# A change to a kernel

A Trainium2 kernel in raw Bass. Each change is traced through the code before it is run; then its result is given, and at the end why.

## The inputs

From the reference program:

~~~python
D_MODEL = 1024
BATCH = 1
SEQ = 512
DEPTH = 2
MEM_LEN = 256
D_POOL = D_MODEL // 2
POOL_WINDOWS = (2, 4, 8, 16)
N_POOL_GROUPS = len(POOL_WINDOWS)
POOL_GROUP_DIM = D_POOL // N_POOL_GROUPS
D_SG = D_MODEL // 2
N_SG_HEADS = 4
SG_HEAD_DIM = D_SG // N_SG_HEADS
CHUNK = 128
D_CONV = D_MODEL
CONV_WIDTH = 3
N_XHEADS = 4
XHEAD_DIM = D_MODEL // N_XHEADS
N_GROUPS = 4
EXPERTS_PER_GROUP = 8
N_EXPERTS = N_GROUPS * EXPERTS_PER_GROUP
TOP_K_INNER = 2
D_EXPERT = 512
DISPATCH_BLOCK = 128
N_EVEN = (DEPTH + 1) // 2
N_ODD = DEPTH // 2
ALPHA = (2.0 * DEPTH) ** 0.25
BETA = (8.0 * DEPTH) ** -0.25
LN_EPS = 1e-5
kernel_name = "hybrid_pool_sgate_shortconv_hmoe_deepnorm"
_drawn_inputs = setup_inputs
def setup_inputs(seed: int = 0) -> dict:
    key = jax.random.key(seed)
    ks = iter(jax.random.split(key, 40))
    f32 = jnp.float32
    D = D_MODEL
    def nrm(shape, scale):
        return jax.random.normal(next(ks), shape, f32) * scale
    d_in_even = D_POOL + 2 * D_SG
    return {
        "x": nrm((BATCH, SEQ, D), 1.0),
        "mem": nrm((BATCH, MEM_LEN, D), 1.0),
        "w_in_even": nrm((N_EVEN, D, d_in_even), D ** -0.5),
        "w_pool": nrm((N_EVEN, N_POOL_GROUPS, POOL_GROUP_DIM, POOL_GROUP_DIM), POOL_GROUP_DIM ** -0.5),
        "pool_scale": 1.0 + nrm((N_EVEN, D_POOL), 0.1),
        "ln_v_g": 1.0 + nrm((N_EVEN, D_SG), 0.02),
        "ln_v_b": nrm((N_EVEN, D_SG), 0.02),
        "w_spatial": nrm((N_EVEN, N_SG_HEADS, CHUNK, CHUNK), CHUNK ** -0.5),
        "b_spatial": 1.0 + nrm((N_EVEN, N_SG_HEADS, CHUNK), 0.1),
        "w_out_even": nrm((N_EVEN, D_POOL + D_SG, D), (D_POOL + D_SG) ** -0.5 * BETA),
        "w_in_odd": nrm((N_ODD, D, 3 * D_CONV), D ** -0.5),
        "conv_w": nrm((N_ODD, D_CONV, CONV_WIDTH), CONV_WIDTH ** -0.5),
        "conv_b": nrm((N_ODD, D_CONV), 0.02),
        "w_out_odd": nrm((N_ODD, D_CONV, D), D_CONV ** -0.5 * BETA),
        "wq_x": nrm((DEPTH, D, D), D ** -0.5),
        "wk_x": nrm((DEPTH, D, D), D ** -0.5),
        "wv_x": nrm((DEPTH, D, D), D ** -0.5 * BETA),
        "wo_x": nrm((DEPTH, D, D), D ** -0.5 * BETA),
        "ln_g": 1.0 + nrm((DEPTH, 3, D), 0.02),
        "ln_b": nrm((DEPTH, 3, D), 0.02),
        "wr_group": nrm((DEPTH, D, N_GROUPS), D ** -0.5),
        "br_group": nrm((DEPTH, N_GROUPS), 0.01),
        "wr_expert": nrm((DEPTH, N_GROUPS, D, EXPERTS_PER_GROUP), D ** -0.5),
        "br_expert": nrm((DEPTH, N_GROUPS, EXPERTS_PER_GROUP), 0.01),
        "w1": nrm((DEPTH, N_EXPERTS, D, D_EXPERT), D ** -0.5),
        "w3": nrm((DEPTH, N_EXPERTS, D, D_EXPERT), D ** -0.5),
        "w2": nrm((DEPTH, N_EXPERTS, D_EXPERT, D), D_EXPERT ** -0.5 * BETA),
    }
def setup_inputs(seed=0):
    import zlib
    import numpy as np
    out = dict(_drawn_inputs(seed))
    spreads = {}
    factors = {'ln_v_g': 24.374,
     'ln_v_b': 22.972,
     'conv_b': 5.206,
     'br_group': 47.615,
     'br_expert': 7.54,
     'b_spatial': 3.417}
    for name, (base, spread) in spreads.items():
        noise = np.random.default_rng([zlib.crc32(name.encode()), seed]).standard_normal(out[name].shape)
        drawn = base * np.exp(spread * noise) if base else spread * noise
        out[name] = __import__('jax').numpy.asarray(drawn.astype(out[name].dtype))
    for name, factor in factors.items():
        out[name] = (out[name] * factor).astype(out[name].dtype)
    return out
~~~

## The kernel

This version passes the check below. Parts that the changes do not touch are left out, as marked.

~~~python
from contextlib import ExitStack
import concourse.bass as bass
from concourse import mybir
F32, F32R, I32 = mybir.dt.float32, mybir.dt.float32r, mybir.dt.int32
ALU, ACT, AX = mybir.AluOpType, mybir.ActivationFunctionType, mybir.AxisListType
P = 128
D = 1024
KD = D // P
S = 512
TT = S // P
MEM = 256
MT = MEM // P
HALF = 512
SG_HEADS = 4
HEADS, HEAD_DIM = 4, 256
WINDOWS = (2, 4, 8, 16)
PAD = max(WINDOWS)
GROUPS, PER_GROUP = 4, 8
EXPERTS = GROUPS * PER_GROUP
# ... lines 20 to 25 left out
SLOTS = 64
PAIRS = EXPERTS // 2
MORE_BLOCKS = 2 * S // SLOTS
# ... lines 29 to 32 left out
RING = 6
RAW = 2
SPLIT_HALVES = 2
BANKS = 8
PAIR_TILES = 6
# ... lines 38 to 44 stand in the diff
def schedule():
    jobs, stream = {}, []
    count = [0]
    def job(*name):
        jobs[name] = count[0]
        count[0] += 1
        return jobs[name]
    def tile(kind, what, l, c, *last):
        stream.append((kind, (what, l, c), jobs.get(last)))
# ... lines 54 to 70 left out
    def xt_jobs(site, ts):
        for t in ts:
            for g in range(2):
                job("xt", site, t, g)
# ... lines 75 to 85 stand in the diff
            for g in range(4):
                job("pool_y", g)
# ... lines 88 to 129 left out
            v_tile(1, 0)
            first_pair(l, (2, 3))
# ... lines 132 to 142 stand in the diff
        for t in range(TT):
            for c in range(2):
                job("sum", l, t, c)
        if l + 1 < DEPTH:
            xt_jobs(3 * l + 3, range(TT))
    return jobs, stream
def place_tiles(jobs, stream):
    uses, release = [0] * RING, [None] * RING
    tile_slots, splits, moe_uses = {}, {}, {}
    raws = 0
    for kind, name, last in stream:
        if kind in ("split", "whole"):
            slot = raws % RAW
            raws += 1
            free = release[slot]
            if kind == "split":
                number = len(splits)
# ... lines 160 to 165 left out
        elif kind == "moe":
            l, j = name[1:]
            slot = TILE_SLOT[j]
            moe_uses.setdefault(l, {})[slot] = uses[slot]
            free = release[slot]
        elif kind == "ahead":
            tile_slots[name] = (None, None, ("filled", last))
            continue
# ... lines 174 to 180 stand in the diff
        tile_slots[name] = (slot, uses[slot], free)
    return tile_slots, splits, moe_uses
def count_highs():
    done, total = {}, 0
    for l in range(DEPTH):
        for step, n in ((("xt", 3 * l), 2 * TT), (("mix", l), TT if l else KD), (("mem", l), 0 if l else 1), (("xt", 3 * l + 1), 2 * TT), (("o", l), KD)):
# ... lines 187 to 189 left out
class Signals:
    def __init__(self, landed, filled, drained, gathered, silu, index_ready, stored, pool_step,
                 job0, slot_uses, ahead, runs, pair0, pairs):
        self.landed, self.filled, self.drained = landed, filled, drained
        self.gathered, self.silu, self.index_ready, self.stored = gathered, silu, index_ready, stored
        self.pool_step = pool_step
        self.ahead = ahead
        self.job0, self.slot_uses, self.pair0, self.pairs = job0, slot_uses, pair0, pairs
        self.rounds = pairs // 2
        self.runs = runs
# ... lines 200 to 204 left out
    def bank(self, j):
        return (self.job0 + j) % BANKS
    def wait_filled(self, eng, j, p, before=0):
        eng.wait_ge(self.filled[self.bank(j)], (self.job0 + j) // BANKS + 1 - before + p)
    def wait_drained(self, eng, j, p, before=0):
        eng.wait_ge(self.drained[self.bank(j)], (self.job0 + j) // BANKS + 1 - before + p)
def trunk(nc, x, mem, w_in_even, w_pool, pool_scale, ln_v_g, ln_v_b, w_spatial, b_spatial,
          w_out_even, w_in_odd, conv_w, conv_b, w_out_odd, wq_x, wk_x, wv_x, wo_x,
          ln_g, ln_b, wr_group, br_group, wr_expert, br_expert, w1, w3, w2, out):
    jobs, stream = schedule()
    tile_slots, splits, moe_uses = place_tiles(jobs, stream)
    highs_done = count_highs()
    with ExitStack() as ctx:
        def sb(name, shape, dt=F32):
            return ctx.enter_context(nc.sbuf_tensor(name, shape, dt))
        def sem(name):
            return ctx.enter_context(nc.semaphore(name))
# ... lines 222 to 229 left out
        area_x = sb("area_x", [P, 4096])
# ... lines 231 to 233 left out
        area_b = sb("area_b", [P, 4160])
# ... lines 235 to 239 left out
        x_hi, x_lo = parts("x_hi", area_x_at, KD, S), parts("x_lo", area_a_at, KD, S)
        o_hi, o_lo = parts("o_hi", area_a_at, KD, S), parts("o_lo", area_b_at, KD, S)
        area_kv = sb("area_kv", [P, 4096])
# ... lines 243 to 247 left out
        before = sb("before", [P, P])
# ... lines 249 to 263 left out
        iota_e = sb("iota_e", [P, EXPERTS])
        first_more = sb("first_more", [P, EXPERTS])
# ... lines 266 to 273 left out
        upper = sb("upper", [P, 1])
        gather_index = [sb(f"gather_index{u}", [P, 1], I32) for u in range(2)]
# ... lines 276 to 282 stand in the diff
        at = area_b[:, 0:4 * (PAD + S)].rearrange("p (g s) -> p g s", g=4)
        ut = area_b[:, 4 * (PAD + S):4 * (PAD + S) + 4 * S].rearrange("p (g s) -> p g s", g=4)
        cgt = work[:, :, :].rearrange("p a (m s) -> p (a m) s", m=2)
        zct = area_e[:, 0:4 * (S + 2)].rearrange("p (m s) -> p m s", m=4)
        pt = area_x[:, :].rearrange("p (h m s) -> p h m s", h=HEADS, m=MT)
        vn = area_kv[:, 0:2048].rearrange("p (t c) -> p t c", t=TT)
        dt_ = area_kv[:, 2048:4096].rearrange("p (g s) -> p g s", g=4)
        kt = area_kv[:, 0:2048].rearrange("p (n m) -> p n m", n=KD)
        va = area_kv[:, 2048:4096].rearrange("p (m d) -> p m d", m=MT)
        wpool = area_e[:, 0:512].rearrange("p (g d) -> p g d", g=4)
        wst = area_e[:, 512:1024].rearrange("p (h i) -> p h i", h=SG_HEADS)
        bsp = area_e[:, 1024:1536].rearrange("p (h i) -> p h i", h=SG_HEADS)
# ... lines 295 to 302 stand in the diff
        def small(n):
            used[0] += n
            assert used[0] <= 2 * D
            return flat[:, used[0] - n:used[0]]
# ... lines 307 to 312 left out
        oh = [small(TT * EXPERTS).rearrange("p (t e) -> p t e", t=TT) for _ in range(2)]
        chosen = small((TT + 1) * EXPERTS)
        ranks = small(TT * EXPERTS + EXPERTS)
        rank_i = small(TT * EXPERTS).bitcast(I32).rearrange("p (t e) -> p t e", t=TT)
        rank_hi = small(TT * EXPERTS).bitcast(I32).rearrange("p (t e) -> p t e", t=TT)
# ... lines 318 to 327 stand in the diff
        xg = [area_b[:, 0:1024], area_b[:, 2048:3072]]
        xgt = area_b[:, 1024:2048].rearrange("p (k s) -> p k s", k=KD)
# ... lines 330 to 339 left out
        landed = [sem(f"slot_landed{n}") for n in range(RING)]
        filled = [sem(f"bank_filled{n}") for n in range(BANKS)]
        drained = [sem(f"bank_drained{n}") for n in range(BANKS)]
        w_hi_set = sem("w_hi_set")
# ... lines 344 to 351 stand in the diff
        gb_landed = sem("gb_landed")
        router_landed = sem("router_landed")
# ... lines 354 to 360 stand in the diff
        rstd_ready = sem("rstd_ready")
        x_ready = sem("x_ready")
# ... lines 363 to 384 left out
        index_ready = [[sem(f"index_ready{u}{b}") for b in "ab"] for u in range(2)]
        stored = [[sem(f"stored{u}{b}") for b in "ab"] for u in range(2)]
# ... lines 387 to 393 stand in the diff
                                [sem(f"{m}_drained{n}") for n in range(BANKS)],
                                [sem(f"{m}_gathered{u}") for u in range(2)], sem(f"{m}_silu"),
                                [[sem(f"{m}_index{u}{b}") for b in "ab"] for u in range(2)],
                                [[sem(f"{m}_stored{u}{b}") for b in "ab"] for u in range(2)],
                                sem(f"{m}_step"), BANKS, [0] * RING, (0,) * PAIR_TILES, 0, PAIRS, MORE_PAIRS))
        def wait_filled(eng, *name):
            eng.wait_ge(filled[jobs[name] % BANKS], jobs[name] // BANKS + 1)
        def wait_drained(eng, *name):
            eng.wait_ge(drained[jobs[name] % BANKS], jobs[name] // BANKS + 1)
        def bank(*name):
            return ps[:, jobs[name] % BANKS, :]
        def is_drained(*name):
            return drained[jobs[name] % BANKS], 1
        def tile_view(slot, k):
            return ring[:, slot, 0:k * (KD * HALF // k)].rearrange("p (k n) -> p k n", k=k)
        split_chunks = KD // SPLIT_HALVES
        def split_number(what, l, c):
            return splits[what, l, c][0]
        def wait_pair_free(eng, number):
# ... lines 413 to 417 left out
        def _(sp):
# ... lines 419 to 422 left out
            source = {}
# ... lines 424 to 433 left out
            def wait_free(free):
                if free and free[0] == "filled":
                    sp.wait_ge(filled[free[1] % BANKS], free[1] // BANKS + 1)
                elif free:
                    sp.wait_ge(w_lo_set, SPLIT_HALVES * (free[1] + 1))
            def expert_rows(w, l, e, k):
                return w[l, bass.ds(e, 1)].rearrange("o (p k) n -> p (o k) n", k=k)
            def load_expert(l, sig, j, blocks):
                a, b = blocks
                w, e, k = ((w1, a, 8), (w3, a, 8), (w1, b, 8), (w3, b, 8), (w2, a, 4), (w2, b, 4))[j]
                slot = TILE_SLOT[j]
                sp.dma_start(tile_view(slot, k), expert_rows(w, l, e, k)).then_inc(sig.landed[slot], 16)
            def load_pair(l, sig, i, blocks, js=range(PAIR_TILES)):
                for j in js:
                    sig.wait_filled(sp, TILE_LAST[j], i, before=1)
                    load_expert(l, sig, j, blocks)
            def wait_stored(sig):
                for u in range(2):
                    for b in range(2):
                        sp.wait_ge(sig.stored[u][b], 16 * (sig.stored0 + sig.rounds))
            def load_outputs(l):
# ... lines 455 to 464 stand in the diff
                    slot, _, free = tile_slots[name]
                    wait_free(free)
                    sp.dma_start(tile_view(slot, KD), source[name]).then_inc(landed[slot], 16)
                    if name == ("cg", 1, 0):
                        load_outputs(0)
                elif kind == "moe":
                    wait_free(tile_slots[name][2])
# ... lines 472 to 480 stand in the diff
                    count = sp.value_load(more[0:1, 0:1], min_val=0, max_val=MORE_BLOCKS - 1)
                    with sp.If(count > 0):
                        with sp.Fori(0, MORE_PAIRS) as i:
                            a = sp.value_load(more[0:1, bass.ds(2 * i + 1, 1)], min_val=0, max_val=EXPERTS - 1)
                            b = sp.value_load(more[0:1, bass.ds(2 * i + 2, 1)], min_val=0, max_val=EXPERTS - 1)
                            load_pair(l, rest[l], i, (a, b))
                        for j in set(TILE_LAST):
                            rest[l].wait_filled(sp, j, MORE_PAIRS - 1)
# ... lines 489 to 491 left out
            for t in range(TT):
                sp.wait_ge(x_ready, TT * (3 * DEPTH - 1) + t + 1)
                sp.dma_start(out[0, t * P:(t + 1) * P, :], xs[:, t, :]).then_inc(out_stored, 16)
            sp.wait_ge(out_stored, 16 * TT)
        @block.tensor
        def _(pe):
# ... lines 498 to 505 left out
            def weights(what, l, c):
                slot, uses, _ = tile_slots[what, l, c]
                pe.wait_ge(landed[slot], 16 * uses)
                return tile_view(slot, KD)
            known = set()
            def split_product(dst, tile, x_known, operands, w_low_last=False):
                number = split_number(*tile)
                passes = ((0, 0), (1, 0), (0, 1)) if w_low_last else ((0, 0), (0, 1), (1, 0))
                for n, (x_low, w_low) in enumerate(passes):
                    if n == 0 or x_low:
                        x_known(x_low)
                    for k in range(KD):
                        if k % split_chunks == 0 and not x_low and (number, w_low, k) not in known:
                            known.add((number, w_low, k))
                            pe.wait_ge(w_lo_set if w_low else w_hi_set, SPLIT_HALVES * number + k // split_chunks + 1)
# ... lines 521 to 524 left out
            def columns(name, tile, m, x_known):
                turn = split_number(*tile) % 2
                dst, done = begin(*name)
                split_product(dst, tile, x_known, lambda k, x_low, w_low: (
                    (w_hi, w_lo)[w_low][turn][:, k, m * P:(m + 1) * P], (x_hi, x_lo)[x_low][:, k, :])).then_inc(done, 1)
            def rows(name, tile, parts_, t, x_known, w_low_last=False):
                turn = split_number(*tile) % 2
                dst, done = begin(*name)
                split_product(dst, tile, x_known, lambda k, x_low, w_low: (
                    parts_[x_low][:, k, t * P:(t + 1) * P], (w_hi, w_lo)[w_low][turn][:, k, :]), w_low_last)\
                    .then_inc(done, 1)
            def mem_known(low):
# ... lines 537 to 551 stand in the diff
            def transposes(name, pieces):
                dst, done = begin(*name)
                for q, piece in enumerate(pieces):
                    mm = pe.transpose(dst[:, q * P:(q + 1) * P], piece, ident[:, :])
                mm.then_inc(done, 1)
            def transpose_x(site, ts):
                for t in ts:
                    if site:
                        pe.wait_ge(x_ready, TT * (site - 1) + t + 1)
                    else:
                        pe.wait_ge(x_landed[t], 16)
                    for g in range(2):
                        transposes(("xt", site, t, g), [xs[:, t, (4 * g + q) * P:(4 * g + q + 1) * P] for q in range(4)])
            def wait_xt(site, ts=range(TT)):
                for t in ts:
                    for g in range(2):
                        wait_drained(pe, "xt", site, t, g)
# ... lines 569 to 575 left out
            def split_keys(c):
                turn = split_number("k", 0, c) % 2
# ... lines 578 to 597 left out
            def values(l, c):
                w = weights("v", l, c)
                for m in range(MT):
                    dst, done = begin("v", l, c, m)
                    for k in range(KD):
                        mm = pe.matmul(dst, memt[:, k, m * P:(m + 1) * P], w[:, k, :], start=(k == 0), stop=(k == KD - 1))
# ... lines 604 to 610 stand in the diff
                pe.wait_ge(tril_set, 1)
                transposes(("wst",), [wst[:, h, :] for h in range(SG_HEADS)])
# ... lines 613 to 628 left out
                def mixed(low, t, c):
                    if (t, c) != ROWS_ORDER[0]:
                        return
                    if not low:
                        pe.wait_ge(hi_set, highs_done["mix", 0])
# ... lines 634 to 638 left out
            def odd_mixer():
# ... lines 640 to 643 left out
                def mixed(low, t, c):
                    if c == 0:
                        if not low:
                            pe.wait_ge(hi_set, highs_done["xt", 3] + t + 1)
# ... lines 648 to 659 left out
            def attention(l):
# ... lines 661 to 686 left out
                def mixed(low, t, c):
                    if (t, c) != ROWS_ORDER[0]:
                        return
                    if not low:
                        pe.wait_ge(hi_set, highs_done["o", l])
# ... lines 692 to 695 left out
            def route(l, t):
# ... lines 697 to 719 left out
            def pair(sig, u, i):
                p = 2 * i + u
# ... lines 722 to 729 stand in the diff
                def bank_of(j):
                    sig.wait_drained(pe, j, p, before=1)
# ... lines 732 to 766 left out
            def experts(l):
# ... lines 768 to 775 left out
                with pe.If(count > 0):
                    for j in range(BANKS):
                        main[l].wait_drained(pe, j, PAIRS - 1)
# ... lines 779 to 786 left out
            def sums(l):
                pe.wait_ge(diag_set, l + 1)
                for t in range(TT):
                    for c in range(2):
                        dst, _ = begin("sum", l, t, c)
                        pe.matmul(dst, diag[:, 2 * TT, :], xs[:, t, c * HALF:(c + 1) * HALF], start=True, stop=False)
                for t in range(TT):
                    pe.wait_ge(y_landed[t], 16 * (l + 1))
                    for c in range(2):
                        n = jobs["sum", l, t, c] % BANKS
                        for e in range(2):
                            mm = pe.matmul(ps[:, n, :], diag[:, 2 * t + e, :],
# ... lines 799 to 805 stand in the diff
                else:
                    odd_mixer()
# ... lines 808 to 833 left out
        def _(act):
            def drain(name, dst, src, func=ACT.Copy, **how):
                wait_filled(act, *name)
# ... lines 837 to 844 stand in the diff
                             bank("xt", site, t, g).rearrange("p (q s) -> p q s", q=4))
            def copy_xt(site, ts):
                for t in ts:
                    for g in range(2):
                        name = ("xt", site, t, g)
                        drain(name, xt[:, 4 * g:4 * g + 4, t * P:(t + 1) * P],
                              bank(*name).rearrange("p (q s) -> p q s", q=4))
            def split_weights(what, l, c):
# ... lines 853 to 860 stand in the diff
                for j in range(2):
                    n = 4 * c + 2 * j
                    drain(("k", l, c, j), kt[:, n:n + 2, :], bank("k", l, c, j).rearrange("p (q m) -> p q m", q=2))
            def values(l, c):
# ... lines 865 to 874 stand in the diff
                split_weights("mix", 0, 0)
                for m in range(4):
                    drain(("gate_u", m), ut[:, m, :], bank("gate_u", m), ACT.Gelu_apprx_tanh)
                drain(("wst",), wst[:, :, :], bank("wst").rearrange("p (h i) -> p h i", h=SG_HEADS))
# ... lines 879 to 886 left out
                for m in range(MT):
                    for g in range(2):
                        drain(("memt", m, g), memt[:, 4 * g:4 * g + 4, m * P:(m + 1) * P],
# ... lines 890 to 895 left out
            def odd_mixer():
                split_weights("z", 1, 0)
                for c in range(2):
                    for m in range(4):
                        if c:
                            wait_drained(act, "z", 0, m)
                        drain(("cg", c, m), cgt[:, m, :], bank("cg", c, m))
# ... lines 903 to 912 left out
            def attention(l):
                split_weights("q", l, 1)
                for m in range(4):
                    drain(("q", l, 0, m), qt[:, m, :], bank("q", l, 0, m))
                split_weights("wo", l, 0)
                for m in range(4):
                    drain(("q", l, 1, m), qt[:, 4 + m, :], bank("q", l, 1, m))
# ... lines 920 to 928 left out
                for j in range(8):
                    t, hp = j // 2, j % 2
                    drain(("pt", l, j), pt[:, 2 * hp:2 * hp + 2, :, t * P:(t + 1) * P],
# ... lines 932 to 952 left out
            def experts(l):
                with act.Fori(0, main[l].rounds) as i:
                    for u in range(2):
                        pair(main[l], u, i)
                act.wait_ge(more_known, l + 1)
                count = act.value_load(more[0:1, 0:1], min_val=0, max_val=MORE_BLOCKS - 1)
                with act.If(count > 0):
                    with act.Fori(0, rest[l].rounds) as i:
# ... lines 961 to 967 stand in the diff
                    split_weights("k", 0, 1)
                    keys(0, 0)
# ... lines 970 to 972 left out
                    values(0, 0)
# ... lines 974 to 979 stand in the diff
                copy_xt(3 * l + 2, range(3))
# ... lines 981 to 995 left out
        def _(dve):
# ... lines 997 to 999 left out
            def link(ins):
                steps[0] += 1
                ins.then_inc(dve_step, 1)
                dve.wait_ge(dve_step, steps[0])
            def measure(parts):
                turn = norms[0] % 2
# ... lines 1006 to 1009 left out
                dve.tensor_scalar(var_eps[turn][:, :], mean_var[turn][:, 1:2], LN_EPS, None, ALU.add).then_inc(var_ready, 1)
                norms[0] += 1
                return norms[0]
            def normalize(row, norm):
                turn = (norm - 1) % 2
# ... lines 1015 to 1017 left out
            def low(hi, lo, src):
                highs[0] += 1
                dve.wait_ge(hi_set, highs[0])
                return dve.tensor_tensor(lo, src, hi.bitcast(F32), ALU.subtract)
            def low_xt(site, t):
                for g in range(2):
                    cols = (slice(None), slice(4 * g, 4 * g + 4), slice(t * P, (t + 1) * P))
                    low(x_hi[cols], x_lo[cols], bank("xt", site, t, g).rearrange("p (q s) -> p q s", q=4))\
                        .then_inc(*is_drained("xt", site, t, g))
            def split_weights(what, l, c):
                number = split_number(what, l, c)
                slot, uses, _ = tile_slots[what, l, c]
                wait_pair_free(dve, number)
                for n in range(SPLIT_HALVES):
                    ks = slice(n * split_chunks, (n + 1) * split_chunks)
                    dve.wait_ge(w_hi_set, SPLIT_HALVES * number + n + 1)
                    dve.tensor_tensor(w_lo[number % 2][:, ks, :], tile_view(slot, KD)[:, ks, :],
                                      w_hi[number % 2][:, ks, :].bitcast(F32), ALU.subtract).then_inc(w_lo_set, 1)
            def layer_norm(site, residual, ahead=False, between=lambda t: None):
# ... lines 1037 to 1040 left out
                def end(t, begun):
                    pieces, norm = begun
                    turn = (norm - 1) % 2
                    if t == 0:
                        dve.wait_ge(gb_landed, 32 * (site + 1))
# ... lines 1046 to 1051 left out
                    for signal, value in read[t][len(pieces):]:
                        dve.wait_ge(signal, value)
                    dve.wait_ge(rstd_ready, norm)
                    dve.scalar_tensor_tensor(out=xs[:, t, :], in0=xs[:, t, :], scalar=rstd[turn][:, 0:1], in1=gb[:, 1, :],
                                             op0=ALU.mult, op1=ALU.add).then_inc(x_ready, 1)
# ... lines 1057 to 1067 left out
                dve.wait_ge(x_ready, TT * (site + 1))
# ... lines 1069 to 1092 left out
            def even_mixer():
# ... lines 1094 to 1098 left out
                for t in range(TT):
                    wait_drained(dve, "gate_v", t)
# ... lines 1101 to 1103 left out
                    dve.tensor_tensor(v, v, lnvb, ALU.add).then_inc(vn_ready, 1)
                split_weights("gate_u", 0, 0)
                for g, w in enumerate(WINDOWS):
                    wait_drained(dve, "pool_a", g)
                    src, span, turn = at[:, g, :], 1, 0
                    while span < w:
                        dst = work[:, turn, 0:PAD + S]
                        link(dve.tensor_tensor(dst[:, 2 * span - 1:], src[:, 2 * span - 1:], src[:, span - 1:PAD + S - span], ALU.add))
                        src, span, turn = dst, 2 * span, 1 - turn
# ... lines 1113 to 1115 left out
                    head = src[:, PAD:PAD + w - 1]
                    link(dve.tensor_tensor(head, head, inv_count[:, 0:w - 1], ALU.mult))
                    dve.tensor_tensor(dt_[:, g, 0:w - 1], head, a[:, 0:w - 1], ALU.subtract).then_inc(pooled, 1)
                    dve.wait_ge(pooled, g + 1)
                split_weights("mix", 0, 0)
                for g in range(4):
                    highs[0] += 1
                    dve.wait_ge(hi_set, highs[0])
# ... lines 1124 to 1126 left out
                def low_gated(h):
                    low(x_hi[:, 4 + h, :], x_lo[:, 4 + h, :], work[:, h % 2, 0:S]).then_inc(mixt_ready, 1)
                for h in range(SG_HEADS):
# ... lines 1130 to 1139 left out
                    dve.tensor_tensor(gate, gate, ut[:, h, :], ALU.mult).then_inc(gated, 1)
# ... lines 1141 to 1144 left out
                low(mem_hi[:, :, :], mem_lo[:, :, :], memt[:, :, :]).then_inc(mem_lo_set, 1)
            def odd_mixer():
                split_weights("z", 1, 0)
                link(dve.memset(zct[:, :, 0:2], 0.0))
                for c in range(2):
# ... lines 1150 to 1156 left out
                    for m in range(4):
# ... lines 1158 to 1165 left out
                        dve.tensor_tensor(conv, bank("bg", c, m), conv, ALU.mult).then_inc(*is_drained("bg", c, m))
# ... lines 1167 to 1169 left out
                for t in range(TT):
                    cols = (slice(None), slice(None), slice(t * P, (t + 1) * P))
                    low(x_hi[cols], x_lo[cols], mixt[cols]).then_inc(mixt_ready, 1)
                split_weights("mix", 1, 1)
            def attention(l):
                def find_max(j):
                    wait_filled(dve, "s", l, j)
                    link(dve.tensor_reduce(smax[:, j % 2, :], bank("s", l, j).rearrange("p (h m) -> p h m", h=2), AX.X, ALU.max))
                    dve.tensor_scalar(nsmax[:, j % 2, :], smax[:, j % 2, :], -SCALE, None, ALU.mult).then_inc(smax_ready, 1)
# ... lines 1179 to 1191 left out
                for n in range(8):
                    low(o_hi[:, n, :], o_lo[:, n, :], bank("o", l, n)).then_inc(*is_drained("o", l, n))
                split_weights("wo", l, 1)
            def first_of(cands, values, top, iota, least, onehot):
                shape = list(values.shape)
# ... lines 1197 to 1201 left out
            def take_logits(l, ts):
                for t in ts:
                    wait_filled(dve, "route", l, t)
                    dve.tensor_tensor(logits[:, t, :], bank("route", l, t)[:, 0:NROUTE], br[:, :], ALU.add)\
                       .then_inc(*is_drained("route", l, t))
            def router(l):
                take_logits(l, (2, 3))
                for t in range(TT):
                    wait_drained(dve, "route", l, t)
# ... lines 1211 to 1219 left out
                first_of(cand, lm, v0, iota_e[:, :], scr, oh[0])
                link(dve.scalar_tensor_tensor(out=lm, in0=oh[0], scalar=-3 * BIG, in1=lm, op0=ALU.mult, op1=ALU.add))
                link(dve.tensor_reduce(v1, lm, AX.X, ALU.max))
                first_of(cand, lm, v1, iota_e[:, :], scr, oh[1])
                link(dve.memset(chosen[:, TT * EXPERTS:], 0.0))
# ... lines 1225 to 1230 stand in the diff
                wait_drained(dve, "rank", l)
                rank_t = ranks[:, 0:TT * EXPERTS].rearrange("p (t e) -> p t e", t=TT)
                link(dve.tensor_copy(rank_i, rank_t))
                link(dve.tensor_scalar(extra_i, ranks[:, TT * EXPERTS:], float(SLOTS - 1), None, ALU.add))
                shift = SLOTS.bit_length() - 1
# ... lines 1236 to 1247 stand in the diff
                link(dve.tensor_tensor(slot, slot, rank_hi, ALU.add))
                link(dve.tensor_tensor(slot, slot, iota_e[:, :].unsqueeze(1).broadcast_to(rows), ALU.add))
                link(dve.scalar_tensor_tensor(out=slot, in0=rank_i, scalar=float(SLOTS), in1=slot, op0=ALU.mult, op1=ALU.add))
                for c in range(2):
                    link(dve.tensor_tensor(cand, oh[c], slot, ALU.mult))
# ... lines 1253 to 1256 left out
                half = [P, 2 * TT, SLOTS]
# ... lines 1258 to 1271 left out
                   .then_inc(rows_known, 1)
                dve.tensor_scalar(from_row[SLOTS:P, :], raw[SLOTS:P, 1:BLOCKS:2], 1, None, ALU.logical_shift_right)\
# ... lines 1274 to 1280 stand in the diff
                dve.wait_ge(gate_exp_ready, 2 * (l + 1))
                link(dve.tensor_reduce(gsum, exp_g, AX.X, ALU.add))
                link(dve.scalar_tensor_tensor(out=gsum, in0=dexp, scalar=1.0, in1=gsum, op0=ALU.add, op1=ALU.mult))
                link(dve.reciprocal(scr, gsum))
                link(dve.tensor_copy(gates[:, :, 0:1], scr.unsqueeze(2)))
# ... lines 1286 to 1289 left out
                dve.tensor_scalar(diag[:, 2 * TT, :], ident[:, :], ALPHA, None, ALU.mult).then_inc(diag_set, 1)
# ... lines 1291 to 1302 left out
            def experts(l):
                with dve.Fori(0, main[l].rounds) as i:
                    for u in range(2):
                        pair(main[l], u, i)
                dve.wait_ge(more_known, l + 1)
                count = dve.value_load(more[0:1, 0:1], min_val=0, max_val=MORE_BLOCKS - 1)
                with dve.If(count > 0):
# ... lines 1310 to 1318 stand in the diff
                if l == 0:
# ... lines 1320 to 1345 left out
        def _(pool):
            sets = [0]
            norms = [0]
            def link(ins):
                sets[0] += 1
                ins.then_inc(pool_set, 1)
                pool.wait_ge(pool_set, sets[0])
            def powers(n):
                for _ in range(n):
                    turn = norms[0] % 2
                    norms[0] += 1
                    pool.wait_ge(var_ready, norms[0])
                    pool.tensor_tensor(rstd[turn][:, :], var_eps[turn][:, :], minus_half[:, :], ALU.pow).then_inc(rstd_ready, 1)
            def load_gb(site):
                if site:
                    pool.wait_ge(x_ready, TT * site)
# ... lines 1362 to 1373 left out
                pool.dma_start(wr[:, :, 0:GROUPS], wr_group[l].rearrange("(k p) g -> p k g", p=P)).then_inc(router_landed, 16)
            def load_biases(l):
# ... lines 1376 to 1389 stand in the diff
                pool.wait_ge(rows_known, 3 * (l + 1))
                pool.wait_ge(x_stored, 16 * TT * (l + 1))
# ... lines 1392 to 1440 left out
            pool.affine_select(out=ident[:, :], in_=ident[:, :], compare_op=ALU.not_equal, fill=1.0, base=0,
                               pattern=[[-1, P]], channel_multiplier=1).then_inc(ident_set, 1)
            link(pool.memset(ones[:, :], 1.0))
            pool.affine_select(out=before[:, :], in_=ones[:, :], compare_op=ALU.is_gt, fill=0.0, base=0,
                               pattern=[[1, P]], channel_multiplier=-1).then_inc(ident_set, 1)
# ... lines 1446 to 1455 left out
            pool.affine_select(out=wst, in_=wst, compare_op=ALU.is_ge, fill=0.0, base=0,
                               pattern=[[0, SG_HEADS], [-1, P]], channel_multiplier=1).then_inc(tril_set, 1)
# ... lines 1458 to 1460 left out
            pool.iota(first_more[:, :], [[-1, EXPERTS]], base=EXPERTS - 1, channel_multiplier=0,
                      allow_small_or_imprecise_dtypes=True)
            pool.iota(number_a[:, :].rearrange("p (c t) -> p c t", c=2), [[1, 2], [2 * P, TT]], base=-INVALID,
                      channel_multiplier=2, allow_small_or_imprecise_dtypes=True)
# ... lines 1465 to 1472 left out
            for l in range(DEPTH):
                powers(TT)
# ... lines 1475 to 1481 stand in the diff
                    load_biases(l + 1)
                experts(l)
# ... lines 1484 to 1504 left out
~~~

## The check

Each version is built for the chip and then run in the instruction-level simulator with its race detector on. The run must end, and the outputs must be finite and agree with the reference within bounds. A version can fail by a data race, a semaphore race, a deadlock, NaN or inf, wrong values, a read of memory that it has not written, or a refusal by the build. The simulator fills memory that was never written with NaN and refuses most reads of bytes that still belong to an earlier tile.

## Change 1, to the kernel above

~~~diff
--- before.py
+++ after.py
@@ -38,7 +38,7 @@
 XG0, XG1, HA, HB, TA, YA, TB, YB = range(8)
 TILE_LAST = (HA, HA, HB, HB, YA, YB)
 TILE_SLOT = (4, 5, 2, 3, 1, 0)
-AHEAD = (1, 0, 0, 0, 0, 0)
+AHEAD = ((1, 0, 0, 0, 0, 0), (1, 1, 0, 0, 0, 0))
 ROWS_ORDER = ((0, 0), (1, 0), (0, 1), (1, 1), (2, 0), (3, 0), (2, 1), (3, 1))
 WO_ORDER = ((0, 0), (1, 0), (0, 1), (1, 1), (2, 0), (2, 1), (3, 0), (3, 1))
 ROUTE_FIRST, ROUTE_AT = (0, 1), (3, 0)
@@ -75,11 +75,12 @@
     def first_pair(l, js):
         for j in js:
             tile("moe", "moe", l, j)
-    xt_jobs(0, range(TT))
     for l in range(DEPTH):
         if l == 0:
             for what in ("gate_v", "pool_a", "gate_u"):
                 for m in range(4):
+                    if what == "gate_v":
+                        xt_jobs(0, [m])
                     job(what, m)
                 tile("split", what, l, 0, what, 3)
             job("wst")
@@ -132,11 +133,12 @@
         job("table", l)
         if l == 0:
             v_tile(1, 1)
-            tile("ahead", "ahead", l, None, "route", l, TT - 1)
+            tile("ahead", "ahead", l, 0, "route", l, TT - 1)
             first_pair(l, (4, 5))
         else:
             first_pair(l, (4, 5, 0, 1, 2, 3))
-            tile("ahead", "ahead", l, None, "route", l, TT - 1)
+            tile("ahead", "ahead", l, 1, "o", l, KD - 1)
+            tile("ahead", "ahead", l, 0, "route", l, TT - 1)
         jobs["moe", l] = count[0]
         tile("pairs", "moe", l, None)
         count[0] += BANKS * PAIRS
@@ -174,7 +176,7 @@
         else:
             l = name[1]
             for j, slot in enumerate(TILE_SLOT):
-                uses[slot] += PAIRS - 1 - AHEAD[j]
+                uses[slot] += PAIRS - 1 - AHEAD[l][j]
                 release[slot] = ("filled", jobs["moe", l] + BANKS * (PAIRS - 1) + TILE_LAST[j])
             continue
         uses[slot] += 1
@@ -276,7 +278,7 @@
         store_index = [[sb(f"store_index{u}{b}", [P, 1], I32) for b in "ab"] for u in range(2)]
         more = sb("more", [P, 1 + MORE_BLOCKS], I32)
         ps = ctx.enter_context(nc.psum_tensor("ps", [P, BANKS, HALF], F32))
-        tile_ahead = area_x[:, :].rearrange("p (k n) -> p k n", k=KD)
+        tile_ahead = [area[:, :].rearrange("p (k n) -> p k n", k=KD) for area in (area_x, area_kv)]
         xt = area_x[:, :].rearrange("p (k s) -> p k s", k=KD)
         mixt = area_b[:, 0:4096].rearrange("p (k s) -> p k s", k=KD)
         qt = mixt
@@ -295,8 +297,6 @@
         lnvg, lnvb = area_e[:, 1536:2048], area_e[:, 2048:2560]
         mem_rows = gb
         memt = area_e[:, 0:2048].rearrange("p (k m) -> p k m", k=KD)
-        upto = area_b[:, 1024:2048].rearrange("p (a b) -> p a b", a=EXPERTS)
-        upto_x = area_b[:, 2048:3072].rearrange("p (a b) -> p a b", a=EXPERTS)
         more_x = area_b[:, 3072:3072 + MORE_BLOCKS * EXPERTS].rearrange("p (a b) -> p a b", a=MORE_BLOCKS)
         flat = work[:, :, :].rearrange("p a b -> p (a b)")
         used = [0]
@@ -318,10 +318,11 @@
         slot = small(TT * EXPERTS).rearrange("p (t e) -> p t e", t=TT)
         gmax, gmin, v0, v1, gsum, dexp, scr = (small(TT) for _ in range(7))
         extra_i = small(EXPERTS).bitcast(I32)
-        extra, upto_n, base_n = small(EXPERTS), small(EXPERTS), small(EXPERTS)
+        scan = [small(EXPERTS // 2 + EXPERTS) for _ in range(2)]
+        upto_n, below_n = (scan[1][:, EXPERTS // 2 - n:EXPERTS // 2 - n + EXPERTS] for n in range(2))
+        base_n = small(EXPERTS)
         place_n = small(2 * TT)
         more_n = small(MORE_BLOCKS)
-        iota_b = small(MORE_BLOCKS)
         diag = flat[:, 0:(2 * TT + 1) * P].rearrange("p (n s) -> p n s", n=2 * TT + 1)
         at_slot = area_a[:, 0:2 * TT * P].rearrange("p (n s) -> p n s", n=2 * TT)
         at_block = area_a[:, 2 * TT * P:2 * TT * (P + BLOCKS)].rearrange("p (n b) -> p n b", n=2 * TT)
@@ -344,8 +345,9 @@
         w_lo_set = sem("w_lo_set")
         hi_set = sem("hi_set")
         mem_landed = sem("mem_landed")
+        half_landed = sem("half_landed")
         mem_lo_set = sem("mem_lo_set")
-        ahead_landed = sem("ahead_landed")
+        ahead_landed = [sem(f"ahead_landed{j}") for j in range(2)]
         x_landed = [sem(f"x_landed{n}") for n in range(TT)]
         even_landed = sem("even_landed")
         rows_landed = sem("rows_landed")
@@ -354,7 +356,6 @@
         ident_set = sem("ident_set")
         pool_set = sem("pool_set")
         consts_set = sem("consts_set")
-        mask_set = sem("mask_set")
         tril_set = sem("tril_set")
         dve_step = sem("dve_step")
         var_ready = sem("var_ready")
@@ -387,7 +388,7 @@
         main, rest = [], []
         for l in range(DEPTH):
             main.append(Signals(landed, filled, drained, gathered, silu_done, index_ready, stored, pool_step,
-                                jobs["moe", l], moe_uses[l], AHEAD, l, 0, PAIRS))
+                                jobs["moe", l], moe_uses[l], AHEAD[l], l, 0, PAIRS))
             m = f"more{l}"
             rest.append(Signals([sem(f"{m}_landed{n}") for n in range(RING)],
                                 [sem(f"{m}_filled{n}") for n in range(BANKS)],
@@ -455,10 +456,18 @@
                 wait_stored(main[l])
                 for t in range(TT):
                     sp.dma_start(y_pair[t], y_dram[l].rearrange("(t p r) n -> t p (r n)", p=P, r=4)[t]).then_inc(y_landed[t], 16)
-            for t in range(TT):
+            def load_x(t):
                 sp.dma_start(xs[:, t, :], x[0, t * P:(t + 1) * P, :]).then_inc(x_landed[t], 16)
             for n, (kind, name, _) in enumerate(stream):
                 l = name[1]
+                if n == 0:
+                    load_x(0)
+                    for half, signal in enumerate((half_landed, landed[tile_slots[name][0]])):
+                        ks = slice(half * split_chunks, (half + 1) * split_chunks)
+                        sp.dma_start(tile_view(tile_slots[name][0], KD)[:, ks, :], source[name][:, ks, :]).then_inc(signal, 16)
+                    for t in range(1, TT):
+                        load_x(t)
+                    continue
                 if n == 2:
                     sp.dma_start(mem_rows[:, :, :], mem[0].rearrange("(m p) d -> p m d", p=P)).then_inc(mem_landed, 16)
                 if kind in ("split", "whole"):
@@ -472,9 +481,10 @@
                     load_expert(l, main[l], name[2], (0, 1))
                 elif kind == "ahead":
                     wait_free(tile_slots[name][2])
-                    sp.dma_start(tile_ahead, expert_rows(w1, l, 2, 8)).then_inc(ahead_landed, 16)
+                    j = name[2]
+                    sp.dma_start(tile_ahead[j], expert_rows((w1, w3)[j], l, 2, 8)).then_inc(ahead_landed[j], 16)
                 else:
-                    load_pair(l, main[l], 1, (2, 3), [j for j in range(PAIR_TILES) if not AHEAD[j]])
+                    load_pair(l, main[l], 1, (2, 3), [j for j in range(PAIR_TILES) if not AHEAD[l][j]])
                     with sp.Fori(2, PAIRS) as i:
                         load_pair(l, main[l], i, (2 * i, 2 * i + 1))
                     sp.wait_ge(more_known, l + 1)
@@ -537,15 +547,15 @@
                 if ("mem", low) not in known:
                     known.add(("mem", low))
                     pe.wait_ge(mem_lo_set if low else hi_set, 1 if low else highs_done["mem", 0])
-            def xt_known(site):
+            def xt_known(site, ts=range(TT)):
                 def wait(low):
-                    if (site, low) in known:
+                    if ("xt", site, low, ts[-1]) in known:
                         return
-                    known.add((site, low))
+                    known.add(("xt", site, low, ts[-1]))
                     if not low:
-                        pe.wait_ge(hi_set, highs_done["xt", site])
+                        pe.wait_ge(hi_set, highs_done["xt", site] - 2 * (TT - 1 - ts[-1]))
                     else:
-                        for t in range(TT):
+                        for t in ts:
                             for g in range(2):
                                 wait_drained(pe, "xt", site, t, g)
                 return wait
@@ -604,7 +614,8 @@
                     mm.then_inc(done, 1)
             def even_mixer():
                 for t in range(TT):
-                    rows(("gate_v", t), ("gate_v", 0, 0), (x_hi, x_lo), t, xt_known(0), w_low_last=True)
+                    transpose_x(0, [t])
+                    rows(("gate_v", t), ("gate_v", 0, 0), (x_hi, x_lo), t, xt_known(0, [t]), w_low_last=True)
                 for what in ("pool_a", "gate_u"):
                     for m in range(4):
                         columns((what, m), (what, 0, 0), m, xt_known(0))
@@ -722,8 +733,8 @@
                 def tile(j, k):
                     slot = TILE_SLOT[j]
                     if sig.ahead[j] and isinstance(i, int) and u == 1:
-                        pe.wait_ge(ahead_landed, 16 * (sig.runs + 1))
-                        return tile_ahead
+                        pe.wait_ge(ahead_landed[j], 16 if j else 16 * (sig.runs + 1))
+                        return tile_ahead[j]
                     apart = 0 if isinstance(i, int) else sig.ahead[j]
                     pe.wait_ge(sig.landed[slot], 16 * (sig.slot_uses[slot] + 1 - apart + p))
                     return tile_view(slot, k)
@@ -799,7 +810,6 @@
                                            y_pair[t][:, e * D + c * HALF:e * D + (c + 1) * HALF], start=False, stop=(e == 1))
                         mm.then_inc(filled[n], 1)
             pe.wait_ge(ident_set, 2)
-            transpose_x(0, range(TT))
             for l in range(DEPTH):
                 if l == 0:
                     even_mixer()
@@ -837,8 +847,8 @@
                 act.activation(dst, src, func, **how).then_inc(*is_drained(*name))
             def high(dst, src, func=ACT.Copy, **how):
                 act.activation(dst, src, func, **how).then_inc(hi_set, 1)
-            def high_xt(site):
-                for t in range(TT):
+            def high_xt(site, ts=range(TT)):
+                for t in ts:
                     for g in range(2):
                         wait_filled(act, "xt", site, t, g)
                         high(x_hi[:, 4 * g:4 * g + 4, t * P:(t + 1) * P],
@@ -853,8 +863,11 @@
                 number = split_number(what, l, c)
                 slot, uses, _ = tile_slots[what, l, c]
                 wait_pair_free(act, number)
-                act.wait_ge(landed[slot], 16 * uses)
                 for n in range(SPLIT_HALVES):
+                    if number == 0 and n == 0:
+                        act.wait_ge(half_landed, 16)
+                    else:
+                        act.wait_ge(landed[slot], 16 * uses)
                     ks = slice(n * split_chunks, (n + 1) * split_chunks)
                     act.activation(w_hi[number % 2][:, ks, :], tile_view(slot, KD)[:, ks, :], ACT.Copy).then_inc(w_hi_set, 1)
             def keys(l, c):
@@ -865,10 +878,16 @@
                 for m in range(MT):
                     drain(("v", l, c, m), va[:, m, c * HALF:(c + 1) * HALF], bank("v", l, c, m))
             def even_mixer():
+                high_xt(0, [0])
                 split_weights("gate_v", 0, 0)
-                split_weights("pool_a", 0, 0)
                 for t in range(TT):
-                    drain(("gate_v", t), vn[:, t, :], bank("gate_v", t), ACT.Gelu_apprx_tanh)
+                    if t + 1 < TT:
+                        high_xt(0, [t + 1])
+                    if t + 1 == TT:
+                        split_weights("pool_a", 0, 0)
+                    if t:
+                        drain(("gate_v", t - 1), vn[:, t - 1, :], bank("gate_v", t - 1), ACT.Gelu_apprx_tanh)
+                drain(("gate_v", TT - 1), vn[:, TT - 1, :], bank("gate_v", TT - 1), ACT.Gelu_apprx_tanh)
                 split_weights("gate_u", 0, 0)
                 for m in range(4):
                     drain(("pool_a", m), at[:, m, PAD:PAD + S], bank("pool_a", m))
@@ -961,7 +980,6 @@
                         for u in range(2):
                             pair(rest[l], u, i)
             for l in range(DEPTH):
-                high_xt(3 * l)
                 if l == 0:
                     even_mixer()
                     split_weights("k", 0, 0)
@@ -974,6 +992,7 @@
                     split_weights("q", 0, 0)
                     values(0, 1)
                 else:
+                    high_xt(3)
                     odd_mixer()
                 high_xt(3 * l + 1)
                 attention(l)
@@ -1225,6 +1244,8 @@
                 dve.tensor_tensor(chosen[:, 0:TT * EXPERTS].rearrange("p (t e) -> p t e", t=TT), oh[0], oh[1], ALU.add)\
                    .then_inc(chosen_ready, 1)
                 dve.tensor_tensor(dexp, v1, v0, ALU.subtract).then_inc(gate_in_ready, 1)
+                for n in range(2):
+                    link(dve.memset(scan[n][:, 0:EXPERTS // 2], 0.0))
                 dve.memset(xg[0], 0.0).then_inc(xg_cleared, 1)
                 wait_filled(dve, "rank", l)
                 dve.tensor_copy(ranks, bank("rank", l)[:, 0:(TT + 1) * EXPERTS]).then_inc(*is_drained("rank", l))
@@ -1236,12 +1257,13 @@
                 link(dve.tensor_scalar(rank_hi, rank_i, shift, None, ALU.logical_shift_right))
                 link(dve.tensor_scalar(rank_i, rank_i, SLOTS - 1, None, ALU.bitwise_and))
                 link(dve.tensor_scalar(extra_i, extra_i, shift, None, ALU.logical_shift_right))
-                link(dve.tensor_scalar(extra, extra_i, -1.0, 0.0, ALU.add, ALU.max))
-                dve.wait_ge(mask_set, 2 * (l + 1))
-                link(dve.tensor_tensor(upto_x, upto, extra.unsqueeze(1).broadcast_to([P, EXPERTS, EXPERTS]), ALU.mult))
-                link(dve.tensor_reduce(upto_n, upto_x, AX.X, ALU.add))
-                link(dve.tensor_tensor(base_n, upto_n, extra, ALU.subtract))
-                link(dve.tensor_tensor(base_n, base_n, first_more[:, :], ALU.add))
+                head, span, turn = EXPERTS // 2, 1, 0
+                link(dve.tensor_scalar(scan[0][:, head:], extra_i, -1.0, 0.0, ALU.add, ALU.max))
+                while span < EXPERTS:
+                    src, dst = scan[turn], scan[1 - turn]
+                    link(dve.tensor_tensor(dst[:, head:], src[:, head:], src[:, head - span:head - span + EXPERTS], ALU.add))
+                    span, turn = 2 * span, 1 - turn
+                link(dve.tensor_tensor(base_n, below_n, first_more[:, :], ALU.add))
                 rows = [P, TT, EXPERTS]
                 link(dve.scalar_tensor_tensor(out=slot, in0=rank_hi, scalar=0.0, in1=base_n.unsqueeze(1).broadcast_to(rows),
                                               op0=ALU.is_gt, op1=ALU.mult))
@@ -1274,7 +1296,7 @@
                    .then_inc(rows_known, 1)
                 dve.tensor_scalar(to_row[:, :], raw[:, :], 2.0, upper[:, 0:1], ALU.mult, ALU.add).then_inc(rows_known, 1)
                 shape = [P, MORE_BLOCKS, EXPERTS]
-                link(dve.tensor_tensor(more_x, upto_n.unsqueeze(1).broadcast_to(shape), iota_b.unsqueeze(2).broadcast_to(shape), ALU.is_le))
+                link(dve.tensor_tensor(more_x, upto_n.unsqueeze(1).broadcast_to(shape), iota_e[:, 0:MORE_BLOCKS].unsqueeze(2).broadcast_to(shape), ALU.is_le))
                 link(dve.tensor_reduce(more_n, more_x, AX.X, ALU.add))
                 link(dve.tensor_copy(more[:, 0:1], upto_n[:, EXPERTS - 1:EXPERTS]))
                 dve.tensor_scalar(more[:, 1:], more_n, float(EXPERTS - 1), None, ALU.min).then_inc(more_known, 1)
@@ -1310,9 +1332,10 @@
                     with dve.Fori(0, rest[l].rounds) as i:
                         for u in range(2):
                             pair(rest[l], u, i)
-            for t in range(TT):
+            low_xt(0, 0)
+            split_weights("gate_v", 0, 0)
+            for t in range(1, TT):
                 low_xt(0, t)
-            split_weights("gate_v", 0, 0)
             split_weights("pool_a", 0, 0)
             for l in range(DEPTH):
                 dve.wait_ge(consts_set, 1)
@@ -1376,14 +1399,6 @@
                 pool.dma_start(br[:, 0:GROUPS], br_group[l:l + 1, :].partition_broadcast(P)).then_inc(rows_landed, 16)
                 pool.dma_start(br[:, GROUPS:], br_expert[l:l + 1].rearrange("o g e -> o (g e)").partition_broadcast(P))\
                     .then_inc(rows_landed, 16)
-            def masks(l):
-                wait_filled(pool, "wo", l, TT - 1, 1)
-                link(pool.memset(upto, 1.0))
-                pool.affine_select(out=upto, in_=upto, compare_op=ALU.is_ge, fill=0.0, base=0,
-                                   pattern=[[1, EXPERTS], [-1, EXPERTS]], channel_multiplier=0).then_inc(mask_set, 1)
-                pool.wait_ge(x_ready, TT * (3 * l + 2))
-                pool.iota(iota_b, [[1, MORE_BLOCKS]], base=0, channel_multiplier=0,
-                          allow_small_or_imprecise_dtypes=True).then_inc(mask_set, 1)
             def dispatch(l):
                 for t in range(TT):
                     pool.dma_start(x_dram[l][t * P:(t + 1) * P, :], xs[:, t, :]).then_inc(x_stored, 16)
@@ -1475,7 +1490,6 @@
                 load_gb(3 * l + 1)
                 powers(TT)
                 load_gb(3 * l + 2)
-                masks(l)
                 dispatch(l)
                 if l + 1 < DEPTH:
                     load_router(l + 1)
~~~

### Trace

1. The hunks in order.
- AHEAD becomes one row per layer; layer 1 also takes tile 1 ahead.
- `schedule` interleaves `xt_jobs(0, [m])` with `gate_v` jobs, and layer 1 gains `ahead` tile 1, freed by ("o", 1, 7).
- `place_tiles` uses `AHEAD[l][j]`.
- `tile_ahead` becomes two views, over `area_x` and `area_kv`.
- `upto`, `upto_x`, `extra` and `iota_b` go; `scan[0..1]` ([P, 48] in `work`) and `below_n` come, and `upto_n` becomes a view of `scan[1]`.
- Semaphores: `half_landed`, two `ahead_landed`, `mask_set` removed.
- SP loads x tile 0, two halves of the first weight, then x tiles 1 to 3.
- PE: `xt_known(site, ts)`, transposes moved into `even_mixer`, `tile()` picks `tile_ahead[j]`.
- ACT: `high_xt` by tile, the half wait, new order in `even_mixer`.
- DVE: pad memsets, prefix scan, `iota_e` for `iota_b`, `split_weights` moved before later `low_xt`.
- Pool: `masks` removed.

2. New job numbers. xt0 is 0,1; gate_v0 is 2; xt1 is 3,4; gate_v1 is 5; xt2 is 6,7; gate_v2 is 8; xt3 is 9,10; gate_v3 is 11; pool_a starts at 12, as before. PE issues `transpose_x(0, [t])` then `rows(("gate_v", t)...)`, the same order. Banks 0 to 7 are fresh for jobs 0 to 7. Job 8 reuses bank 0 and so needs xt0's first drain; job 10 reuses bank 2 and needs gate_v0's drain; job 13 needs gate_v1's.

3. Can ACT and PE block each other? ACT runs high xt0, split gate_v, high xt1, high xt2, drain gate_v0, high xt3, drain gate_v1, split pool_a, drain gate_v2, drain gate_v3. High xt2 needs jobs 6,7, which follow gate_v1 on PE; gate_v1 needs xt1 high and low plus the split weight, all available. High xt3 needs jobs 9,10; job 10 needs gate_v0's drain, which ACT issued before that high. Job 8 needs DVE's low of xt0, which is DVE's first work. DVE then does split gate_v (w_hi_set 1 and 2), low xt1 to xt3, split pool_a (w_hi_set 3 and 4, given by ACT after high xt3). Every edge points backward, so no cycle.

4. Do the `hi_set` counts still match? ACT's highs come as xt0 g0, g1 = 1, 2 through xt3 = 7, 8; DVE's `low` counts the same order, so ACT has read each bank before DVE reads it. PE waits `highs_done["xt", site] - 2 * (TT - 1 - ts[-1])`: 8 - 6 = 2 for t=0, 4 for t=1, 8 for t=3. The low wait is per tile. Later `xt_known(0)` has key ("xt", 0, low, 3), already recorded by gate_v3, so it is skipped. Tiles 0 to 2 were waited on by the same PE queue in gate_v0 to gate_v2, so nothing is lost.

5. First weight. Half 0 raises `half_landed` to 16, half 1 raises `landed[slot]` to 16, and this tile's `uses` is 1. ACT waits `half_landed` for number 0, n 0, and `landed` for n 1. DVE reads each half only after `w_hi_set` for it. Two DMAs in flight do not share a semaphore, which the Trainium skill's DMA page warns about. The `continue` skips `wait_free`, but the first tile on an empty ring has none. The halves are four chunks each, as ACT slices them.

6. Ahead tile 1. SP waits `filled` of ("o", 1, 7), then writes all 4096 columns of `area_kv` with w3 of expert 2. The readers there are `kt` (scores) and `va` (the o products), both PE work that precedes that fill if `o` is issued in ascending n; the Trainium skill's PE page states matmuls complete in program order. The lines of `attention` on PE that show the order are left out. Is anything else in `area_kv` during layer 1's experts? Layer 1's values are prepared during layer 0 (`v_tile(1, 0)`, `v_tile(1, 1)`), which suggests the area is kept from expert buffers; the lines placing `y_pair` are left out. Outputs are loaded only after `wait_stored`, after pair 1's products.

7. Counts for j=1, slot 5. Pair 0 uses moe_uses+1. Pair 1 in layer 1 waits `ahead_landed[1]` for 16, raised once in the kernel. Pair 2 waits moe_uses+1-1+2 = +2, the second load. Pair 15 waits +15, and `place_tiles` adds one plus 15-1 = 15 in all. Layer 0 has AHEAD 0 for j=1 and ends at 16 uses. `ahead_landed[0]` reaches 16 and 32 for runs 0 and 1. The extra pairs have zeros in `ahead`. Tile j=1 is `(w3, a)` with a = 2, which the load matches.

8. The scan. head = 16. Spans 1, 2, 4, 8, 16 are five steps; turn goes 0 to 1 at the end, so the result is in `scan[1]`. Span 16 reads columns 0 to 31, which includes the whole zero pad. Pads of both buffers are memset and linked, and only columns from 16 are written after. `upto_n` is scan[1][16:48], the inclusive prefix, and `below_n` is [15:47], the exclusive one with pad zero first. The old mask sum gave the same inclusive prefix, minus `extra` for the base. Each step alternates buffers, and `link` orders the same-engine reads.

9. `work` space: 112 columns removed (extra, upto_n, base_n, iota_b), 128 added, so 16 more, under the assert on 2048. The seen pieces sum to about 1170 columns, so the growth is small. `diag` overwrites the first 1152 columns, but is written after `more_known`.

10. `iota_e[:, 0:MORE_BLOCKS]` must be 0 to 15. Its iota line is left out, but `slot` adds `iota_e` to `first_more` (31-e) and a rank above 0 to reach block 32 and up, which fits iota_e = e.

11. Removing `masks` takes Pool's waits on the last wo fill and on `x_ready` ≥ 4(3l+2). `dispatch` then reads `xs` for `x_dram`. Is it left unordered? `load_gb(3 * l + 2)` stands just before and runs `pool.wait_ge(x_ready, TT * site)`, the same 4(3l+2): 8 for layer 0, 20 for layer 1. The store remains ordered.

12. `xg[1]` is `area_b[:, 2048:3072]`, formerly overwritten by `upto_x`. `xg[0]` is memset, and so is `xg[1]`, by `dve.memset(xg[1], 0.0)` in a left-out line. Rows a gather might skip hold zeros or rows gathered earlier, all finite. Finite rows for empty slots do not reach the printed outputs as long as their stores are dropped. The gather lines are left out; no NaN source shows.

13. Weighing: no certain fault appears. The riskiest new access is the w3 load into `area_kv`, closed by the wait on ("o", 1, 7). Lesser doubts are the leftover rows of `xg[1]` and the unseen tenants of `area_kv`. The forecast is a pass.

Verdict before the run: it passes the check (chance of passing: 77 in 100).

### Result

The version passed the check.

## Why change 1 passed

A near version read memory that it had not written, or went out of bounds:

~~~text
RuntimeError: Attempt to read data for sbuf tensor w_hi0_49 (id: 11) accessed memory that's uninitialized
~~~

From that version to this one:

~~~diff
--- before.py
+++ after.py
@@ -550,7 +550,7 @@
             def xt_known(site, ts=range(TT)):
                 def wait(low):
-                    if (site, low, ts[-1]) in known:
+                    if ("xt", site, low, ts[-1]) in known:
                         return
-                    known.add((site, low, ts[-1]))
+                    known.add(("xt", site, low, ts[-1]))
                     if not low:
                         pe.wait_ge(hi_set, highs_done["xt", site] - 2 * (TT - 1 - ts[-1]))
@@ -881,8 +881,12 @@
                 high_xt(0, [0])
                 split_weights("gate_v", 0, 0)
-                high_xt(0, range(1, TT))
-                split_weights("pool_a", 0, 0)
                 for t in range(TT):
-                    drain(("gate_v", t), vn[:, t, :], bank("gate_v", t), ACT.Gelu_apprx_tanh)
+                    if t + 1 < TT:
+                        high_xt(0, [t + 1])
+                    if t + 1 == TT:
+                        split_weights("pool_a", 0, 0)
+                    if t:
+                        drain(("gate_v", t - 1), vn[:, t - 1, :], bank("gate_v", t - 1), ACT.Gelu_apprx_tanh)
+                drain(("gate_v", TT - 1), vn[:, TT - 1, :], bank("gate_v", TT - 1), ACT.Gelu_apprx_tanh)
                 split_weights("gate_u", 0, 0)
                 for m in range(4):
~~~

`known` is one PE set serving at least three purposes. `split_product` stores `(number, w_low, k)` in it; `mem_known` stores `("mem", low)`; `xt_known` stores its own keys. The easiest break is a clash between them, and the change keeps them apart with `known.add(("xt", site, low, ts[-1]))`: four entries, led by a string.

The near version used `(site, low, ts[-1])`. For `rows(("gate_v", 0), ...)` with `xt_known(0, [0])`, `x_known(0)` adds `(0, 0, 0)` first. Then, for split number 0, w_low 0, k = 0, the test `(number, w_low, k) not in known` is false, so the wait on `w_hi_set` in `pe.wait_ge(w_lo_set if w_low else w_hi_set, ...)` is skipped. PE reads `w_hi` before ACT's copy. The message fits: it reports a read of uninitialized bytes of `w_hi0_49`, though it does not name the reading engine. The parent's keys had two entries, and its `ts[-1]` did not exist, so none could equal a three-entry key.

The near version's other differing lines, `high_xt(0, range(1, TT))` before any `gate_v` drain, would likely also stall: job 10 (bank 2) needs `gate_v` 0's drain, which ACT issues only afterwards (not run; the bank wait in `begin` is left out). The printed interleaving drains `gate_v` t - 1 in step. The deciding rule comes from the code: a skipped wait orders nothing; the message confirms it.

On a chip. No chip run of this version is shown, and a pass in the simulator leaves that open.

The trace in hindsight. Step 3 decided most: it ordered ACT's `high_xt` calls and `gate_v` drains against jobs 8 and 10, closing the stall that the near version's ACT order invites. Step 4 quoted the new key `("xt", 0, low, 3)` but tested only whether later waits are lost, never whether the key can equal `(number, w_low, k)` in the same set; that clash is the fault the near version met. Step 6 (contents of `area_kv`, order of the `o` products), step 10 (`iota_e`) and step 12 (gather rows) rested on left-out lines; the pass settles them for the simulator only.

To carry over. When a memo set of already-made waits gains keys of a new shape, list every key shape stored in that set and check that no two kinds can be equal, starting with the first trip where all indices are 0.
